# A change to a kernel

A Trainium2 kernel in Tile. Each change is traced through the code before it is run; then its result is given, and at the end why.

## The inputs

From the reference program:

~~~python
D_MODEL = 1024
BATCH = 1
SEQ = 512
DEPTH = 2
BLOCK_Q = 128
EPS = 1e-6
NEG_INF = -1e30
ROPE_THETA = 10000.0
MLA_HEADS = 8
MLA_Q_RANK = 256
MLA_KV_RANK = 128
MLA_NOPE = 64
MLA_ROPE = 32
MLA_QK = MLA_NOPE + MLA_ROPE
MLA_V = 64
SB_HEADS = 8
SB_DIM = 64
SB_WIDTH = SB_HEADS * SB_DIM
FOX_HEADS = 16
FOX_DIM = 64
FOX_WIDTH = FOX_HEADS * FOX_DIM
D_FF = ((8 * D_MODEL // 3 + 255) // 256) * 256
EVEN_IN = MLA_Q_RANK + MLA_KV_RANK + MLA_ROPE + 3 * SB_WIDTH
EVEN_OUT = MLA_HEADS * MLA_V + SB_WIDTH
ODD_IN = 3 * FOX_WIDTH + FOX_HEADS
ODD_OUT = FOX_WIDTH
DEPTH_2 = 1
N_MEM = 256
MLSTM_HEADS = 4
MLSTM_HEAD_DIM = D_MODEL // MLSTM_HEADS
MLSTM_DIM = MLSTM_HEADS * MLSTM_HEAD_DIM
MLSTM_CHUNK = 128
CONV_WIDTH = 4
SGU_GROUPS = 8
SGU_GROUP_DIM = D_MODEL // SGU_GROUPS
SGU_DIM = SGU_GROUPS * SGU_GROUP_DIM
SGU_CHUNK = 128
N_BRANCH = 2
IN_WIDTHS = (2 * MLSTM_DIM, MLSTM_DIM, MLSTM_DIM, MLSTM_HEADS, MLSTM_HEADS, SGU_DIM, SGU_DIM, N_BRANCH * D_MODEL)
def setup_inputs(seed=0):
    out = dict(first_inputs(seed))
    for name, value in second_inputs(seed + 1).items():
        if name != "x":
            out[name + "_2"] = value
    return out
def setup_inputs(seed=0):
    import zlib
    import numpy as np
    out = dict(_drawn_inputs(seed))
    spreads = {}
    factors = {'l0_mla_q_a_norm': 3.482,
     'l0_mla_q_norm': 2.677,
     'l0_mla_k_norm': 2.927,
     'norm_mix_g_2': 4.083,
     'b_gate_2': 8.0,
     'conv_b_2': 35.214,
     'mh_norm_g_2': 8.0,
     'sgu_norm_g_2': 5.923,
     'b_s_2': 5.2,
     'norm_x_g_2': 8.0,
     'norm_mem_g_2': 8.0,
     'norm_moe_g_2': 3.078,
     'b_rg_2': 29.988,
     'b_re_2': 19.912,
     'norm_f_g_2': 7.947}
    for name, (base, spread) in spreads.items():
        noise = np.random.default_rng([zlib.crc32(name.encode()), seed]).standard_normal(out[name].shape)
        drawn = base * np.exp(spread * noise) if base else spread * noise
        out[name] = __import__('jax').numpy.asarray(drawn.astype(out[name].dtype))
    for name, factor in factors.items():
        out[name] = (out[name] * factor).astype(out[name].dtype)
    return out
~~~

## The kernel

This version passes the check below. Parts that the changes do not touch are left out, as marked.

~~~python
from contextlib import ExitStack
import concourse.bass as bass
import concourse.tile as tile
from concourse import mybir
F32 = mybir.dt.float32
F32R = mybir.dt.float32r
BF = mybir.dt.bfloat16
I32 = mybir.dt.int32
U32 = mybir.dt.uint32
AF = mybir.ActivationFunctionType
ALU = mybir.AluOpType
AX = mybir.AxisListType
PSUM = bass.MemoryType.PSUM
D = 1024
# ... lines 15 to 22 left out
class K:
    def __init__(self, ctx, tc, a, o):
# ... lines 25 to 29 left out
        self.tmp = self.wstack.enter_context(tc.tile_pool(name="tmp", bufs=2))
        self.act = self.wstack.enter_context(tc.tile_pool(name="act", bufs=1))
        self.wp = self.wstack.enter_context(tc.tile_pool(name="wp", bufs=1))
        self.ps = e(tc.tile_pool(name="ps", bufs=4, space=PSUM))
# ... lines 34 to 48 left out
    def table(self, name):
        self.tc.keep_in_program_order(self.nc.scalar.preload_act_table_set(name))
    def at(self):
        return self.pa.tile([128, 512], F32, name="at", tag="at")
    def mm(self):
        return self.ps.tile([128, 512], F32, name="mm", tag="mm")
# ... lines 55 to 88 left out
        mt(ps, ahi, bhi, start=start, stop=False)
        mt(ps, ahi, blo, start=False, stop=False)
        mt(ps, alo, bhi, start=False, stop=stop)
    def ws(self, *args, **kw):
        for _ in self.ws_steps(*args, **kw):
            pass
    def ws_steps(self, src, nk, C, hT, evac, N=512):
        nj = C // 128
        ps = [None] * nj
        for piece in self.wload(src, nk, C):
# ... lines 99 to 108 left out
        for _ in self.ts_steps(*args, **kw):
            pass
    def ts_steps(self, src, nk, C, hT, evac, nt=4, first=False, last=False, whole=False, bank=None):
        ps = [None] * nt
# ... lines 113 to 121 left out
        for size in sizes:
            group = [kk for _ in range(size) for kk in next(pieces)]
            for t in range(nt):
                if group[0][0] == 0:
                    ps[t] = (bank or self.mm)()
                for k, hi, lo in group:
                    ah, al = hT(k)
                    sl = slice(t * 128, (t + 1) * 128)
# ... lines 130 to 135 left out
    def rstd(self, out, ss, n, act=False):
        nc = self.nc
        w = ss.shape[-1]
        P = ss.shape[0]
        v = self.tmp.tile([128, 8], F32, name="rs_v", tag="rs_v")[:P, :w]
        r = self.tmp.tile([128, 8], F32, name="rs_r", tag="rs_r")[:P, :w]
        q = self.tmp.tile([128, 8], F32, name="rs_q", tag="rs_q")[:P, :w]
        tt = nc.vector.tensor_tensor
        nc.vector.tensor_scalar(v, ss, 1.0 / n, EPS, op0=ALU.mult, op1=ALU.add)
        if act:
            nc.scalar.activation(r, v, AF.Ln)
            nc.scalar.activation(r, r, AF.Exp, scale=-0.5)
        else:
            nc.vector.tensor_scalar(r.bitcast(I32), v.bitcast(I32), -0.5, 1597463007.0, op0=ALU.mult, op1=ALU.add)
        for i in range(1 if act else 3):
            if w == 1:
                nc.vector.scalar_tensor_tensor(q, r, v, r, op0=ALU.mult, op1=ALU.mult)
            else:
                tt(out=q, in0=r, in1=r, op=ALU.mult)
                tt(out=q, in0=q, in1=v, op=ALU.mult)
            nc.vector.tensor_scalar(q, q, -0.5, 1.5, op0=ALU.mult, op1=ALU.add)
            tt(out=out if act or i == 2 else r, in0=r, in1=q, op=ALU.mult)
    def bcast(self, src, n, name, pool=None, tag=None, eng=None, bufs=1):
        t = (pool or self.tmp).tile([128, n], F32, name=name, tag=tag or name, bufs=bufs)
        (eng or self.nc.gpsimd).dma_start(t[:], bass.AP(tensor=src.tensor, offset=src.offset, ap=[[0, 128], [1, n]]))
        return t
    def norm_tile(self, src, gb, n=D, act=True):
        nc = self.nc
        xn = self.tmp.tile([128, D], F32, name="xn", tag="xn")[:, :n]
        ss = self.tmp.tile([128, 1], F32, name="ss", tag="ss", bufs=4)
        nc.scalar.activation(xn, src, AF.Square, accum_out=ss[:])
        rs = self.tmp.tile([128, 1], F32, name="rs", tag="rs", bufs=4)
# ... lines 168 to 170 left out
    def split_out(self, ps, hi, lo):
        self.nc.scalar.copy(hi, ps)
        self.nc.vector.tensor_tensor(out=lo, in0=ps, in1=hi.bitcast(F32), op=ALU.subtract)
# ... lines 174 to 193 left out
    def ffn(self, g, wgu, wdn):
        nc = self.nc
        gb = self.bcast(g, D, "gb")
        with self.tc.tile_pool(name="ff", bufs=1) as fp:
# ... lines 198 to 208 left out
            hT = self.norm_T(gb)
            for (b0, b1) in ((0, 6), (6, 11)):
                hs = []
                for b in range(b0, b1):
# ... lines 213 to 225 left out
                    if b == 0:
                        ps = [self.mm() for _ in range(4)]
                        for t in range(2):
                            sl = slice(t * 256, (t + 1) * 256)
                            for j in range(4):
                                js = slice(j * 128, (j + 1) * 128)
                                for k in range(8):
                                    bh, bl = hT(k)
                                    self.mm3(ps[j][:, sl], w0[k][0][:, js], w0[k][1][:, js], bh[:, sl], bl[:, sl], k == 0, k == 7)
                                if t == 1:
                                    evac(j, ps[j])
                    else:
                        self.ws(wgu[b], 8, 512, hT, evac)
                nk = 2 * (b1 - b0)
                for half in range(2):
                    def evac2(t, ps):
                        xs = self.x[:, t, half * 512:(half + 1) * 512]
                        nc.vector.tensor_tensor(out=xs, in0=xs, in1=ps[:], op=ALU.add)
                    self.ts(wdn[half][:, 2 * b0:2 * b1, :], nk, 512, lambda k: (hs[k][0][:], hs[k][1][:]), evac2, last=b0 > 0 and half == 1)
# ... lines 245 to 249 left out
    def attn_steps(self, pool, pairs):
        nc = self.nc
        po = {}
        def logits(s):
# ... lines 254 to 257 left out
            for h in range(2):
# ... lines 259 to 265 left out
                nc.scalar.activation(p[:, :n], ps[:, :n], AF.Exp, bias=nm[:], accum_out=l[:])
                nc.vector.reciprocal(l[:], l[:])
                nc.vector.tensor_scalar(p[:, :n], p[:, :n], l[:], None, op0=ALU.mult)
                out.append(p)
            return out
        def turn(s, ps):
            i = s % 4
            out = []
            for h, p in enumerate(ps):
# ... lines 275 to 280 left out
                out.append(pT)
            return out
        def values(s, pTs):
            v, ohi, olo = pairs[s // 4][3:]
            i = s % 4
            if i == 0:
                po[s // 4] = self.mm()
            o = po[s // 4]
            for h, pT in enumerate(pTs):
                for b in range(i + 1):
                    nc.tensor.matmul(o[h * 64:(h + 1) * 64, i * 128:(i + 1) * 128], v(h, b), pT[:, b * 128:(b + 1) * 128], start=b == 0, stop=b == i)
            if i == 3:
                self.split_out(o[:], ohi, olo)
        n = 4 * len(pairs)
        p = logits(0)
        for s in range(n):
            yield s
            pn = logits(s + 1) if s + 1 < n else None
            yield s
            pT = turn(s, p)
            yield s
            values(s, pT)
            p = pn
    def sb_head(self, pool, q, k, v, po):
        nc = self.nc
        sps = {}
        for kb in (3, 2, 1, 0):
            n = 512 - kb * 128
            z = self.mm()
# ... lines 310 to 325 left out
    def sincos(self, pool, pos, keep):
# ... lines 327 to 332 left out
        for i, f in enumerate(INV_FREQ):
# ... lines 334 to 377 left out
    def even_(self):
        nc, a, tc = self.nc, self.a, self.tc
        ex = tc.tile_pool
        hT = self.norm_T(self.bcast(a["l0_attn_norm"], D, "gb"), act=False)
# ... lines 382 to 391 left out
        self.table("natural_log_exp_and_others")
        with ex(name="e_act", bufs=1) as ea:
# ... lines 394 to 399 left out
            with ex(name="e_pre", bufs=1) as ep:
                qag = self.bcast(a["l0_mla_q_a_norm"], 256, "qag", ep)
                kvg = self.bcast(a["l0_mla_kv_a_norm"], 128, "kvg", ep)
                qg = self.bcast(a["l0_mla_q_norm"], 96, "qg", ep)
                kg = self.bcast(a["l0_mla_k_norm"], 96, "kg", ep)
# ... lines 405 to 413 left out
                def ev_a(t, ps):
# ... lines 415 to 418 left out
                    scr = ep.tile([128, 32], F32, name="scr", tag="scr", bufs=2)
                    nc.scalar.activation(scr[:], pj[:, 384:], AF.Square, accum_out=krs[:, t:t + 1])
                    nc.vector.tensor_tensor(out=krr[:, t, 64:], in0=pj[:, 384:], in1=kg[:, 64:], op=ALU.mult)
                    self.rope(ep, krr[:, t:t + 1, :], t, 1)
                self.ts(a["w_a"], 8, 416, hT, ev_a, first=True)
# ... lines 424 to 429 left out
                self.ws(a["w_sbk"], 8, 512, hT, lambda j, ps: self.copy(j, sk[:, j, :], ps[:]))
                for g in range(2):
                    def ev_uq(t, ps):
                        x = ep.tile([128, 4, 96], F32, name="qtm", tag="qtm", bufs=3)
                        sc = ep.tile([128, 4, 96], F32, name="qsc", tag="qsc", bufs=2)
                        ss = ep.tile([128, 4], F32, name="ss4", tag="ss4", bufs=2)
                        p3 = ps[:, :384].rearrange("p (h d) -> p h d", d=96)
                        nc.scalar.activation(sc[:], p3, AF.Square)
                        nc.scalar.copy(x[:], p3)
                        nc.vector.tensor_reduce(out=ss[:], in_=sc[:], op=ALU.add, axis=AX.X)
                        self.rstd(ss[:], ss[:], 96, True)
                        nc.gpsimd.tensor_tensor(out=x[:], in0=x[:], in1=qg[:, None, :].to_broadcast([128, 4, 96]), op=ALU.mult)
                        self.rope(ep, x[:], t, 4)
                        nc.vector.tensor_tensor(out=x[:], in0=x[:], in1=ss[:, :, None].to_broadcast([128, 4, 96]), op=ALU.mult)
                        self.heads_T(x, 4, 96, mq[:, 4 * g:4 * g + 4], t)
                    uq = self.ts_steps(a["w_uq"][g], 2, 384, lambda k: (cqh[:, k], cql[:, k]), ev_uq, bank=self.at)
                    def ev_kv(t, ps):
                        x = ep.tile([128, 4, 96], F32, name="ktm", tag="qtm", bufs=3)
                        sc = ep.tile([128, 4, 96], F32, name="ksc", tag="qsc", bufs=2)
                        ss = ep.tile([128, 4], F32, name="ss4", tag="ss4", bufs=2)
                        p3 = ps[:, :256].rearrange("p (h d) -> p h d", d=64)
                        nc.scalar.activation(sc[:, :, :64], p3, AF.Square)
                        nc.scalar.copy(x[:, :, :64], p3)
                        nc.vector.tensor_copy(mv[:, t, g * 256:(g + 1) * 256], ps[:, 256:])
                        nc.vector.tensor_reduce(out=ss[:], in_=sc[:, :, :64], op=ALU.add, axis=AX.X)
                        nc.vector.tensor_scalar(ss[:], ss[:], krs[:, t:t + 1], None, op0=ALU.add)
                        self.rstd(ss[:], ss[:], 96, True)
                        nc.gpsimd.tensor_tensor(out=x[:, :, :64], in0=x[:, :, :64], in1=kg[:, None, :64].to_broadcast([128, 4, 64]), op=ALU.mult)
                        nc.vector.tensor_tensor(out=x[:, :, :64], in0=x[:, :, :64], in1=ss[:, :, None].to_broadcast([128, 4, 64]), op=ALU.mult)
                        nc.gpsimd.tensor_tensor(out=x[:, :, 64:], in0=krr[:, t:t + 1, 64:].to_broadcast([128, 4, 32]), in1=ss[:, :, None].to_broadcast([128, 4, 32]), op=ALU.mult)
                        self.heads_T(x, 4, 96, mk[:, 4 * g:4 * g + 4], t)
                    ukv = self.ts_steps(a["w_ukv"][g], 1, 512, lambda k: (ckh[:, k], ckl[:, k]), ev_kv, bank=self.at)
                    if g == 0:
                        fill = self.ws_steps(a["w_sbq"], 8, 512, hT, ev_sq)
                    else:
                        fill = self.ts_steps(a["w_sbv"], 8, 512, hT, lambda t, ps: self.copy(t, sv[:, t, :], ps[:]))
                    for steps in (uq, ukv, fill):
                        for _ in steps:
                            pass
            ohi, olo = self.new_T()
            with ex(name="e_at", bufs=1) as ep:
# ... lines 471 to 473 left out
                steps = self.attn_steps(ep, pairs)
                for pr in range(4):
                    for s in steps:
                        if s == 4 * pr + 3:
                            break
                    po = self.mm()
# ... lines 480 to 482 left out
                    self.split_out(po[:], ohi[:, 4 + pr], olo[:, 4 + pr])
                for s in steps:
                    pass
        self.out_proj(a["l0_w_o"], [ohi[:, k] for k in range(8)], [olo[:, k] for k in range(8)])
    def odd(self):
        nc, a, tc = self.nc, self.a, self.tc
        self.table("natural_log_exp_and_others")
        hT = self.norm_T(self.bcast(a["l1_attn_norm"], D, "gb"))
        with tc.tile_pool(name="o_act", bufs=1) as oa:
            v = oa.tile([128, 4, D], F32, name="fv")
# ... lines 493 to 501 left out
            for b in range(2):
# ... lines 503 to 506 left out
                tm.append(t)
            def vproj(b, **kw):
                return self.ts_steps(a["w_fv"][b], 8, 512, hT, lambda t, ps: self.copy(t, v[:, t, b * 512:(b + 1) * 512], ps[:]), **kw)
            for _ in vproj(0, first=True):
                pass
            with tc.tile_pool(name="o_f", bufs=1) as of:
# ... lines 513 to 531 left out
                self.ws(a["w_f"], 8, 128, hT, ev_f)
# ... lines 533 to 536 left out
            with tc.tile_pool(name="o_at", bufs=1) as ep:
                qk = {}
                def proj(b):
                    for n in "qk":
                        qk[n, b] = ep.tile([128, 4, 512], F32, name="f" + n, tag="f" + n, bufs=2)
                    def ev(t, ps):
                        x = tm[t % 2]
                        ss = ep.tile([128, 8], F32, name="ss8", tag="ss8", bufs=2)
                        p3 = ps[:].rearrange("p (h d) -> p h d", d=64)
                        nc.scalar.activation(x[:, :, :64], p3, AF.Square)
                        nc.vector.tensor_reduce(out=ss[:], in_=x[:, :, :64], op=ALU.add, axis=AX.X)
                        self.rstd(ss[:], ss[:], 64, True)
                        nc.vector.tensor_tensor(out=x[:, :, :64], in0=p3, in1=ss[:, :, None].to_broadcast([128, 8, 64]), op=ALU.mult)
                        hs = slice(b * 4, b * 4 + 4)
                        nc.gpsimd.tensor_copy(x[:, 0:4, 64:65], dec[:, t, hs][:, :, None])
                        nc.gpsimd.tensor_copy(x[:, 4:8, 65:66], ndec[:, t, hs][:, :, None])
                        for i, (n, gg) in enumerate((("q", gq), ("k", gk))):
# ... lines 554 to 562 left out
                    return self.ts_steps(a["w_fqk"][b], 8, 512, hT, ev, whole=True)
# ... lines 564 to 569 left out
                for _ in proj(0):
# ... lines 571 to 578 left out
    def mixer(self):
        nc, a, tc = self.nc, self.a, self.tc
        g = nc.gpsimd
        tt = nc.vector.tensor_tensor
        stt = nc.vector.scalar_tensor_tensor
        self.table("natural_log_exp_and_others")
        hT = self.norm_T(self.bcast(a["m_norm_mix"], D, "gb"))
        with tc.tile_pool(name="m_act", bufs=1) as ma:
# ... lines 587 to 589 left out
            vb = ma.tile([128, 4, D], F32, name="vb")
# ... lines 591 to 604 left out
            for blk in range(2):
                self.ts(a["m_w_v"][blk], 8, 512, hT, lambda t, ps: self.copy(t, v[:, t, 2 * blk:2 * blk + 2, :256], ps[:].rearrange("p (h d) -> p h d", d=256)), first=blk == 0)
            with tc.tile_pool(name="m_if", bufs=1) as mi:
# ... lines 608 to 614 left out
                rs = mi.tile([4, 512], F32, name="reset")
# ... lines 616 to 621 left out
                g.memset(rs[:], 1.0)
                g.memset(rs[:].rearrange("p (c t) -> p c t", t=128)[:, :, 0:1], 0.0)
# ... lines 624 to 629 left out
                def ev_if(j, ps):
# ... lines 631 to 637 left out
                    nc.vector.tensor_tensor_scan(b[:], rs[:], z[:], 0.0, op0=ALU.mult, op1=ALU.add)
                    tt(out=R[0:4, :], in0=ig[:], in1=b[:], op=ALU.subtract)
                    for c in range(4):
                        sl = slice(c * 128, (c + 1) * 128)
                        e = slice(c * 128 + 127, c * 128 + 128)
                        nc.vector.tensor_tensor_scan(G[:, sl], zero[:, sl], R[0:4, sl], m[:, c:c + 1], op0=ALU.add, op1=ALU.max)
                        tt(out=m[:, c + 1:c + 2], in0=b[:, e], in1=G[:, e], op=ALU.add)
                    for c in range(4):
                        sl = slice(c * 128, (c + 1) * 128)
                        e = slice(c * 128 + 127, c * 128 + 128)
                        nG = mi.tile([4, 1], F32, name="nG", tag="nG", bufs=2)
                        nc.vector.tensor_scalar(nG[:], G[:, e], -1.0, None, op0=ALU.mult)
                        nc.scalar.activation(R[32:36, sl], G[:, sl], AF.Exp, bias=m[:, c:c + 1], scale=-1.0)
                        nc.scalar.activation(R[96:100, sl], R[0:4, sl], AF.Exp, bias=nG[:])
# ... lines 652 to 664 left out
                self.ws(a["m_w_if"], 8, 128, hT, ev_if)
            self.table("exp_and_others")
            mw = tc.tile_pool(name="m_w", bufs=1)
            self.mark("m.conv")
            with mw as mp:
                def conv(dst, blk):
                    def ev(j, ps):
                        T = blk * 4 + j
                        f = T % 8
                        ac = mp.tile([128, 512], F32, name="ac", tag="ac", bufs=2)
# ... lines 675 to 677 left out
                        th = mp.tile([128, 512], F32, name="th", tag="th", bufs=2)
                        nc.scalar.activation(th[:], ac[:], AF.Tanh)
                        stt(dst[:, :, f, :], th[:].rearrange("p (c t) -> p c t", t=128), 1.0, ac[:].rearrange("p (c t) -> p c t", t=128), op0=ALU.add, op1=ALU.mult)
                    self.ws(a["m_w_qk"][blk], 8, 512, hT, ev)
# ... lines 682 to 684 left out
                mhg = self.bcast(a["m_mh_norm"], D, "gb2", mp)
                nc.vector.tensor_scalar(mhg[:], mhg[:], 0.25, None, op0=ALU.mult)
                for c in range(4):
                    num = mp.tile([128, 4, 257], F32, name="num", tag="num", bufs=1)
                    ss = mp.tile([128, 4], F32, name="mss", tag="mss", bufs=2)
                    for h in range(4):
# ... lines 691 to 693 left out
                        E = mp.tile([128, 128], F32, name="E", tag="E", bufs=3)
# ... lines 695 to 709 left out
                        if c < 3:
# ... lines 711 to 713 left out
                            kw = mp.tile([128, 256], F32, name="kw", tag="kw", bufs=2)
# ... lines 715 to 722 left out
                        sq = mp.tile([128, 256], F32, name="msq", tag="kw", bufs=2)
                        nc.scalar.activation(sq[:], num[:, h, :256], AF.Square, accum_out=ss[:, h:h + 1])
                    r = mp.tile([128, 4], F32, name="mr", tag="mr", bufs=2)
                    r2 = mp.tile([128, 4], F32, name="mr2", tag="mr2", bufs=2)
# ... lines 727 to 731 left out
                    tt(out=ss[:], in0=ss[:], in1=r2[:], op=ALU.mult)
                    self.rstd(r2[:], ss[:], 256)
# ... lines 734 to 737 left out
                def gelu2(x, ps, th):
                    nc.scalar.copy(x, ps)
                    nc.scalar.activation(th, ps, AF.Square)
# ... lines 741 to 745 left out
                for blk in range(2):
                    def ev_sv(t, ps):
                        th = mp.tile([128, 512], F32, name="th", tag="th", bufs=2)
                        gelu2(vb[:, t, blk * 512:(blk + 1) * 512], ps[:], th[:])
                    self.ts(a["m_w_sv"][blk], 8, 512, hT, ev_sv)
                self.mark("m.sgu")
                sgg = self.bcast(a["m_sgu_norm"], D, "gb")
                for t in range(4):
                    xs = vb[:, t, :]
                    sc = self.tmp.tile([128, D], F32, name="xn", tag="xn")
                    s1 = mp.tile([128, 1], F32, name="sgs", tag="sgs", bufs=2)
                    s2 = mp.tile([128, 1], F32, name="sgr", tag="sgr", bufs=2)
                    nc.scalar.activation(sc[:], xs, AF.Square, scale=0.5, accum_out=s1[:])
                    self.rstd(s2[:], s1[:], D)
                    nc.vector.tensor_scalar(s2[:], s2[:], 0.5, None, op0=ALU.mult)
                    stt(xs, xs, s2[:], sgg[:], op0=ALU.mult, op1=ALU.mult)
                wsT = mp.tile([128, 8, 128], F32, name="wsT", tag="num", bufs=1)
# ... lines 763 to 766 left out
                mk = mp.tile([128, 128], F32, name="keep", tag="E", bufs=3)
# ... lines 768 to 775 left out
                for blk in range(2):
                    def ev_u(t, ps):
                        th = mp.tile([128, 512], F32, name="th", tag="th", bufs=2)
                        x = mp.tile([128, 512], F32, name="ux", tag="ac", bufs=2)
# ... lines 780 to 782 left out
                    self.ts(a["m_w_u"][blk], 8, 512, hT, ev_u)
                def gate(w, dst, bias, after=None):
                    for blk in range(2):
                        if bias is not None:
                            gb = self.bcast(bias[blk * 512:(blk + 1) * 512], 512, *(("gb2", mp) if blk else ("gb",)))
                        def ev(t, ps):
                            th = mp.tile([128, 512], F32, name="th", tag="th", bufs=2)
# ... lines 790 to 798 left out
                        self.ts(w[blk], 8, 512, hT, ev, last=after is not None)
# ... lines 800 to 804 left out
                for blk, old in enumerate(("kT", "va")):
# ... lines 806 to 811 left out
            self.cross_mem(ma.tile([128, 2, D], F32, name="mem", tag="C"))
            self.out_proj(a["m_w_out"], *[[yT[k // 4][:, i, k % 4] for k in range(8)] for i in range(2)])
    def cross_mem(self, mem):
        nc, a = self.nc, self.a
        self.table("natural_log_exp_and_others")
# ... lines 817 to 821 left out
        gm = self.bcast(a["x_norm_mem"], D, "gb2", xm)
# ... lines 823 to 825 left out
    def cross(self, n1, n2, n3):
        nc, a, tc = self.nc, self.a, self.tc
        tt = nc.vector.tensor_tensor
        with tc.tile_pool(name="x_act", bufs=1) as xa:
            kT = xa.tile([128, 8, 256], F32, name="xkT")
            v = xa.tile([128, 2, D], F32, name="xv")
# ... lines 832 to 838 left out
            self.pieces, self.rings, self.next_piece = [], [], 0
# ... lines 840 to 842 left out
            self.ring(n1, "ring1", side="right")
            self.mark("x.q")
            hT = self.norm_T(self.bcast(a["x_norm_x"], D, "gb"))
            for b in range(2):
                self.ws(a["x_w_q"][b], 8, 512, hT, lambda j, ps: self.copy(j, qT[:, 4 * b + j, :], ps[:]))
            ohi, olo = self.new_T()
            self.mark("x.attn")
            def logits(s):
# ... lines 851 to 857 left out
                p = xa.tile([128, 256], F32, name="xp", tag="xp", bufs=5)
                l = xa.tile([128, 1], F32, name="xl", tag="xl", bufs=4)
                nc.scalar.activation(p[:], ps[:, :256], AF.Exp, bias=nm[:], scale=0.0625, accum_out=l[:])
# ... lines 861 to 863 left out
            def values(s, p):
                h, i = s // 4, s % 4
                if i == 0:
                    po[h] = [self.mm(), self.mm()]
# ... lines 868 to 870 left out
                pT = xa.tile([128, 256], F32, name="xpT", tag="xp", bufs=5)
# ... lines 872 to 875 left out
                if i == 3:
                    for d in range(2):
                        self.split_out(po[h][d][:], ohi[:, 2 * h + d], olo[:, 2 * h + d])
            po = {}
            p = [logits(0)]
            for s in range(16):
                if s < 15:
                    p.append(logits(s + 1))
                values(s, p[s])
        self.ring(n2, "ring2", side="right")
        self.out_proj(a["x_w_o"], [ohi[:, k] for k in range(8)], [olo[:, k] for k in range(8)])
    def piece(self):
        i = self.next_piece
        if i >= len(self.order):
            return
        self.next_piece += 1
        i %= self.total
        for n, pool in self.rings:
            if i < n:
                break
            i -= n
        t = pool.tile([128, 2, D], F32, name="ring", tag="ring", bufs=n)
        p, r = self.order[self.next_piece - 1]
        src = self.a["e_w13"][p, r] if r < 8 else self.a["e_w2"][p, r - 8]
        self.nc.sync.dma_start(t[:].rearrange("p a b -> p (a b)"), src.rearrange("p a b -> p (a b)") if r < 8 else src.rearrange("p f h c -> p (f h c)"))
        self.pieces.append(t)
    def expert_regs(self, j):
        sl = lambda b: self.regs[0:1, b:b + 16][:, bass.ds(j, 1)]
        sp = [mybir.EngineType.SP]
        return (self.nc.values_load(sl(1), engines=sp, min_val=0, max_val=15),
                self.nc.values_load(sl(17), engines=sp, min_val=0, max_val=1))
    def load_one(self, t, reg, r):
        if r < 4:
            s = self.a["e_w13"][bass.ds(reg[0], 1), 2 * r:2 * r + 2, :, bass.ds(reg[1], 1), :].rearrange("a k p b f -> p (a k b) f")
# ... lines 910 to 918 stand in the diff
            self.piece()
    def moe(self, out):
        nc, a, tc = self.nc, self.a, self.tc
        g = nc.gpsimd
        tt = nc.vector.tensor_tensor
        stt = nc.vector.scalar_tensor_tensor
        ts = nc.vector.tensor_scalar
        red = nc.vector.tensor_reduce
        e = self.ctx.enter_context
        T, E = 64, 32
        ma = e(tc.tile_pool(name="moe_a", bufs=1, side="right"))
        code = ma.tile([128, 4, E], F32, name="code")
        gate = ma.tile([128, 4, E // 2, 3], F32, name="gate")
        ohb = ma.tile([128, 16, E + 1], BF, name="ohb")
        regs = ma.tile([128, 49], I32, name="regs")
# ... lines 934 to 941 left out
        slot = ma.tile([128, 4, E], F32, name="slot")
# ... lines 943 to 945 left out
        def gather(sel, early=False):
            xe = []
            def rows(ps, k0, ts_, flat=False):
                for k in range(2):
                    ks = slice((k0 + k) * 128, (k0 + k + 1) * 128)
# ... lines 951 to 954 left out
            if early:
                for k0 in (0, 2):
                    first.append(self.at())
                    rows(first[-1], k0, (0, 1), True)
                yield xe
            for k0 in range(0, 8, 2):
# ... lines 961 to 966 left out
                xe.append(xp.tile([128, 2, 256], F32, name="xe", tag="xe", bufs=4))
                for k in range(2):
                    o, col = ps[:, k * 256:(k + 1) * 256], gc[:, k0 + k:k0 + k + 1]
                    if k0 % 4:
                        ts(xe[-1][:, k, :], o, col, None, op0=ALU.mult)
                    else:
                        nc.scalar.mul(xe[-1][:, k, :], o, col)
                yield xe
        with tc.tile_pool(name="moe_r", bufs=1, side="right") as mr:
            def T_(shape, name, dt=F32):
                return mr.tile(shape, dt, name=name)
            bias = self.bcast(a["e_b"], 36, "e_bias", mr)
# ... lines 979 to 981 left out
            rs = T_([128, 4], "rs")
# ... lines 983 to 991 left out
            for t in range(4):
                xt = self.x[:, t, :]
                ss = mr.tile([128, 1], F32, name="ss", tag="ss", bufs=4)
                hT = mr.tile([128, 8, 128], F32, name="rhT", tag="rhT", bufs=2)
                for k0 in (0, 4):
# ... lines 997 to 999 left out
                    self.copy(k0 // 4 if t < 2 else 0, hT[:, k0:k0 + 4, :], pt[:].rearrange("p (k c) -> p k c", c=128))
                nc.scalar.activation(sel[:].rearrange("p t a s -> p (t a s)"), xt, AF.Square, accum_out=ss[:])
                self.rstd(rs[:, t:t + 1], ss[:], D, True)
                ps = self.at()
                for k in range(8):
                    nc.tensor.matmul(ps[:, :36], hT[:, k, :], wr[:, k, :], start=k == 0, stop=k == 7)
                stt(L[:, t, :], ps[:, :36], rs[:, t:t + 1], bias[:], op0=ALU.mult, op1=ALU.add)
            self.wstack.close()
            hx = e(tc.tile_pool(name="moe_h", bufs=1, reuse_waits="tile"))
            xp = e(tc.tile_pool(name="moe_x", bufs=1, reuse_waits="tile"))
            hs = [[hx.tile([128, D], F32R, name=f"h{n}{t}") for n in "hl"] for t in range(4)]
            for t in range(4):
                xt, (hh, hl) = self.x[:, t, :], hs[t]
                nc.scalar.copy(hh[:], xt)
                g.tensor_tensor(out=hl[:], in0=xt, in1=hh[:].bitcast(F32), op=ALU.subtract)
            self.ring(self.n3, "ring3")
# ... lines 1016 to 1037 left out
            with tc.high_priority(offset=200):
                steps = gather(lambda t: sel[:, t].rearrange("p a s -> p (a s)"), True)
                for r in (slice(0, 2), slice(2, 4)):
                    choose(r)
                    pr = self.mm()
# ... lines 1043 to 1048 left out
                    xe = next(steps)
# ... lines 1050 to 1063 left out
            tt(out=dn[:], in0=dn[:], in1=rs[:], op=ALU.mult)
            tt(out=e2[:], in0=e2[:], in1=rs[:], op=ALU.mult)
# ... lines 1066 to 1068 left out
            nc.vector.tensor_copy(gate[:, :, :, 2], bc(rs, E // 2))
# ... lines 1070 to 1073 left out
        self.table("silu_and_others")
        mp = e(tc.tile_pool(name="moe_w", bufs=1, side="right", reuse_waits="tile"))
        self.mp, self.xp = mp, xp
        def hidden(pg, pu, gs, r):
            sg = mp.tile([128, 512], F32, name="sg", tag="sgm", bufs=1)
# ... lines 1079 to 1081 left out
        def turn(sg):
            pt = self.mm()
            for f in range(4):
                pe.transpose(pt[:, f * 128:(f + 1) * 128], sg[:, f * 128:(f + 1) * 128], self.ident[:])
            hT = mp.tile([128, 4, 128], F32, name="hT", tag="hT", bufs=1)
            nc.scalar.copy(hT[:].rearrange("p f s -> p (f s)"), pt[:])
            return hT
        def scatter(sel, cols, n):
            pt = self.tr()
            for t in range(4):
                pe.transpose(pt[:, t * 128:(t + 1) * 128], sel(t).bitcast(F32), self.ident[:])
            sT = mp.tile([128, 512], F32R, name="sT", tag="sT", bufs=2)
            nc.scalar.copy(sT[:], pt[:])
            pc = self.tr()
            for t in range(4):
                pe.matmul(pc[:, :n], sel(t).bitcast(F32), cols(t), start=t == 0, stop=t == 3)
# ... lines 1098 to 1118 stand in the diff
            pr_ = mp.tile([128, 4, E], F32, name="pr_j", tag="pr_j", bufs=1)
            cj = mp.tile([128, 4], F32, name="c_j", tag="c_j", bufs=1)
            gj = mp.tile([128, 4, 2], F32, name="g_j", tag="g_j", bufs=1)
            o3 = oh[:, None, :E].to_broadcast([128, 4, E])
            tt(out=pr_[:], in0=code[:], in1=o3, op=ALU.mult)
            red(out=cj[:], in_=pr_[:], op=ALU.add, axis=AX.X)
            ts(cj[:], cj[:], oh[:, E:E + 1], None, op0=ALU.subtract)
            for t in range(4):
                tt(out=pr_[:, t].rearrange("p (a b) -> p a b", b=2), in0=gate[:, t, :, 0:2], in1=oh[:, :E].rearrange("p (a b) -> p a b", b=2), op=ALU.mult)
            red(out=gj[:, :, 0], in_=pr_[:], op=ALU.add, axis=AX.X)
            nc.vector.tensor_copy(gj[:, :, 1], gate[:, :, 0, 2])
            sel = ma.tile([128, 4, 128], F32R, name="sel_j", tag="sel", bufs=1)
            tt(out=sel[:], in0=cj[:, :, None].to_broadcast([128, 4, 128]), in1=io[:, None, :].to_broadcast([128, 4, 128]), op=ALU.is_equal)
            xe = []
            for i in range(2):
                xs = mp.tile([128, 512], F32, name="xs_j", tag=("yh", "yl")[i], bufs=1)
                ps = self.at()
                sl = slice(i * 512, (i + 1) * 512)
                for t in range(4):
                    pe.matmul(ps[:], sel[:, t, :], hs[t][0][:, sl], start=t == 0, stop=False)
                    pe.matmul(ps[:], sel[:, t, :], hs[t][1][:, sl], start=False, stop=t == 3)
                self.copy(i, xs[:], ps[:])
                pt = self.tr()
                for k in range(4):
                    pe.transpose(pt[:, k * 128:(k + 1) * 128], xs[:, k * 128:(k + 1) * 128], self.ident[:])
                k4 = slice(4 * i, 4 * i + 4)
                xe.append(xp.tile([128, 4, 128], F32, name="xe_j", tag="xe", bufs=4))
                tt(out=xe[i][:], in0=pt[:].rearrange("p (k s) -> p k s", s=128), in1=gc[:, k4, None].to_broadcast([128, 4, 128]), op=ALU.mult)
            return (xe,) + scatter(lambda t: sel[:, t, :], lambda t: gj[:, t, :], 2)
        def block(rows, weights):
            xe, sT, gs = rows
            pg, pu = self.mm(), self.mm()
            for k in range(0, 8, 2):
                w = weights(k // 2)
                for kk in range(2):
                    for o, c in ((pg, 0), (pu, 512)):
                        pe.matmul(o[:], xe[k // 4][:, k % 4 + kk, :], w[:, kk, c:c + 512], start=k + kk == 0, stop=k + kk == 7)
            sg = hidden(pg, pu, gs[:, 0:1], gs[:, 1:2])
            hT = turn(sg)
            ys = []
            for i in range(2):
                py = self.mm()
                w = weights(4 + i)[:].rearrange("p a (b c) -> p (a b) c", c=512)
                for f in range(4):
                    pe.matmul(py[:], hT[:, f, :], w[:, f], start=f == 0, stop=f == 3)
                ys.append(split_y(i, py))
            return sT, ys
        def split():
            h = E // 2
            w = mp.tile([128, 4, E], F32, name="sp_w", tag="sgm", bufs=1)
            few = mp.tile([128, 2, h], F32, name="sp_q", tag="pr_j", bufs=1)
# ... lines 1170 to 1183 left out
            w2 = w[:, :, :h]
            stt(w2, s1, 1.0, few[:, 0:1].to_broadcast([128, 4, h]), op0=ALU.is_ge, op1=ALU.mult)
            tt(out=s1, in0=s1, in1=w2, op=ALU.add)
            ts(w2, s2, 1.0, 64.0, op0=ALU.is_ge, op1=ALU.mult)
            ts(w[:, :, h:], s2, 64.0, -128.0, op0=ALU.is_gt, op1=ALU.mult)
            tt(out=s2, in0=s2, in1=w2, op=ALU.add)
            tt(out=s2, in0=s2, in1=w[:, :, h:], op=ALU.add)
        def further():
            q = xp.tile([128, 16, E], F32, name="ov_q", tag="xe", bufs=4)[:]
            tmp = mp.tile([128, 5, E], F32, name="ov", tag="pr_j", bufs=1)[:]
# ... lines 1194 to 1217 left out
        def take():
            w = self.pieces.pop(0)
            return w
# ... lines 1221 to 1228 left out
        def pair(P, sel):
            sT, gs = scatter(lambda t: sel[:, t, P % 2], lambda t: gate[:, t, P, :], 3)
            if P < 2:
                nc.vector.tensor_copy(gs[T:, 0:1], gs[T:, 1:2])
            else:
                ts(gs[:, 1:2], gs[:, 1:2], gs[:, 0:1], second[:, P:P + 1], op0=ALU.subtract, op1=ALU.mult)
                tt(out=gs[:, 0:1], in0=gs[:, 0:1], in1=gs[:, 1:2], op=ALU.add)
            return sT, gs
        def parts(P):
            if P < 2:
                return [(0, T, slice(0, 1)), (T, T, slice(1, 2))]
            x = nc.values_load(regs[0:1, 33 + P:34 + P], engines=[mybir.EngineType.PE], min_val=0, max_val=1)
            return [(0, 32, bass.ds(x, 1)), (32, 32, slice(0, 1)), (64, 64, slice(1, 2))]
        last = iter(())
        def over():
            ws = [self.place() for _ in range(2)]
            n_over = nc.values_load(regs[0:1, 0:1], min_val=0, max_val=15)
            with tc.For_i(0, n_over, 1) as j:
                reg = self.expert_regs(j)
# ... lines 1248 to 1254 stand in the diff
                self.final(out)
            self.mark(f"moe{Q}.{pr}")
            runs = parts(P)
            pg, pu = self.mm(), self.mm()
            for k in range(8):
                next(last, None)
                w = take()
                for o, c in ((pg, 0), (pu, 512)):
                    for s0, n, h in runs:
                        pe.matmul(o[s0:s0 + n, :], xe[k // 2][:, k % 2, 128 * pr + s0:128 * pr + s0 + n], w[:, h, c:c + 512], start=k == 0, stop=k == 7)
                self.piece()
                if not pr and k in (0, 2, 4):
                    next(steps, None)
                if P == 0 and k == 6:
# ... lines 1269 to 1274 stand in the diff
            if pr and Q < 7:
                next(steps)
            if P < 15:
                cols = pair(P + 1, sel)
            if P == 0:
                split()
# ... lines 1281 to 1298 stand in the diff
        over()
    def place(self):
        n, pool = self.rings[0]
        return pool.tile([128, 2, D], F32, name="ring", tag="ring", bufs=n)
    def final(self, out):
        nc, mp = self.nc, self.mp
# ... lines 1305 to 1326 stand in the diff
                    nc.scalar.mul(o, o, rs[:, t:t + 1])
                else:
                    nc.vector.tensor_scalar(o, o, rs[:, t:t + 1], None, op0=ALU.mult)
                (nc.sync if t % 2 else nc.scalar).dma_start(self.o_out[t], o)
    def out_proj(self, w, hi, lo):
        self.mark("out_proj")
        for half in range(2):
            def ev(t, ps):
                xs = self.x[:, t, half * 512:(half + 1) * 512]
                self.nc.vector.tensor_tensor(out=xs, in0=xs, in1=ps[:], op=ALU.add)
            self.ts(w[half], 8, 512, lambda k: (hi[k], lo[k]), ev, last=half == 1)
TWO_PI = 6.283185307179586
PI_LO = 3.1415925
ROUND = 12582912.0
CW = [6.28125, 0.0019350051879882812, 3.0199159819e-07]
INV_FREQ = [1.0, 0.5623413324356079, 0.3162277638912201, 0.17782793939113617, 0.10000000149011612, 0.05623413249850273,
            0.03162277489900589, 0.017782794311642647, 0.009999999776482582, 0.005623413249850273, 0.003162277629598975,
            0.0017782794311642647, 0.0010000000474974513, 0.000562341301701963, 0.0003162277571391314, 0.00017782794020604342]
def pack(i):
    import numpy as np
    w = {}
    def blk(m, c):
        k, f = m.shape
        return np.ascontiguousarray(m.reshape(k // 128, 128, f // c, c).transpose(2, 1, 0, 3))
# ... lines 1351 to 1356 left out
    u = i["l0_mla_w_kv_up"].reshape(128, 2, 4, 2, 64).transpose(0, 1, 3, 2, 4).reshape(128, 1024)
    w["w_ukv"] = blk(u, 512)
    for l in ("l0", "l1"):
        g, u = i[l + "_w_gate"], i[l + "_w_up"]
        gu = np.stack([g.reshape(1024, 11, 256), u.reshape(1024, 11, 256)], 2).reshape(1024, 11 * 512)
# ... lines 1362 to 1368 left out
    z = np.zeros((1024, 28), np.float32)
    w["m_w_if"] = blk(np.concatenate([win[:, 4096:4100], z, win[:, 4100:4104], np.zeros((1024, 92), np.float32)], 1), 128)[0]
# ... lines 1371 to 1374 left out
    w["m_conv_w"] = np.ascontiguousarray(i["conv_w_2"][0].reshape(4, 16, 128).transpose(2, 1, 0))
    w["m_conv_b"] = np.ascontiguousarray(i["conv_b_2"][0].reshape(16, 128).T)
    w["m_w_sT"] = np.ascontiguousarray(i["w_s_2"][0].transpose(2, 0, 1))
    w["m_b_sT"] = np.ascontiguousarray(i["b_s_2"][0].T)
    w["m_b_if"] = np.ascontiguousarray(i["b_if_2"])
    w["m_b_gate"] = np.ascontiguousarray(i["b_gate_2"])
    w["m_norm_mix"] = np.ascontiguousarray(i["norm_mix_g_2"])
    w["m_mh_norm"] = np.ascontiguousarray(i["mh_norm_g_2"])
    w["m_sgu_norm"] = np.ascontiguousarray(i["sgu_norm_g_2"])
    w["x_w_q"] = blk(i["w_xq_2"][0], 512)
    w["x_w_k"] = blk(i["w_xkv_2"][0][:, :1024], 512)
    w["x_w_v"] = blk(i["w_xkv_2"][0][:, 1024:], 512)
    w["x_w_o"] = blk(i["w_xo_2"][0], 512)
    w["x_mem"] = np.ascontiguousarray(i["mem_2"])
    w["x_norm_x"] = np.ascontiguousarray(i["norm_x_g_2"])
    w["x_norm_mem"] = np.ascontiguousarray(i["norm_mem_g_2"])
    w["e_norm_c"] = np.ascontiguousarray(i["norm_moe_g_2"].reshape(8, 128).T)
    w["norm_f"] = np.ascontiguousarray(i["norm_f_g_2"])
    w["e_b"] = np.concatenate([i["b_rg_2"][0], i["b_re_2"][0]])
# ... lines 1394 to 1401 stand in the diff
    w["w_f"] = blk(np.pad(win[:, 3072:], ((0, 0), (0, 112))), 128)[0]
    for n in ("l1_fox_f_bias", "l1_fox_q_norm", "l1_fox_k_norm", "x", "positions", "l0_attn_norm", "l0_mla_q_a_norm", "l0_mla_kv_a_norm", "l0_mla_q_norm", "l0_mla_k_norm", "l0_ffn_norm", "l1_attn_norm", "l1_ffn_norm"):
        w[n] = np.ascontiguousarray(i[n])
    return w
def build(ctx, tc, a, out):
    k = K(ctx, tc, a, out)
    nc = tc.nc
    x3 = a["x"][0].rearrange("(t p) d -> p t d", p=128)
    for t in range(4):
        nc.sync.dma_start(k.x[:, t, :], x3[:, t, :])
    k.even()
    k.ffn(a["l0_ffn_norm"], a["l0_w_gu"], a["l0_w_dn"])
    k.odd()
    k.ffn(a["l1_ffn_norm"], a["l1_w_gu"], a["l1_w_dn"])
    k.mixer()
    k.cross(7, 1, 8)
    k.moe(out)
def kernel(**inputs):
    import numpy as np
    import concourse.bacc as bacc
    from concourse.bass_utils import run_bass_kernel_spmd
    arrays = pack({n: np.asarray(v) for n, v in inputs.items()})
    nc = bacc.Bacc("TRN2", target_bir_lowering=False, num_devices=1)
    a = {n: nc.dram_tensor(n, v.shape, mybir.dt.from_np(v.dtype), kind="ExternalInput").ap() for n, v in arrays.items()}
    out = nc.dram_tensor("out", (1, S, D), F32, kind="ExternalOutput").ap()
# ... lines 1427 to 1430 left out
~~~

## The check

Each version is built for the chip and then run in the instruction-level simulator with its race detector on. The run must end, and the outputs must be finite and agree with the reference within bounds. A version can fail by a data race, a semaphore race, a deadlock, NaN or inf, wrong values, a read of memory that it has not written, or a refusal by the build. The simulator fills memory that was never written with NaN and refuses most reads of bytes that still belong to an earlier tile. Tile gives a tile its slot at its first write; tiles of one tag take their slots in the order in which the code first writes them, while other ready work may be reordered; a deadlock over slots is found when the kernel is built. The race detector takes semaphore waits and drains, with what follows from them, as order. Queue order serves between TensorE's matmuls and transposes, except in the row-tile case below; on another engine it does not order a compute instruction's write after an earlier compute instruction's read, whatever the distance. It also counts as data races, when nothing orders them, two engines on one PSUM bank and 32-partition quadrant, reads included; two matmuls from different row tiles of one tiling mode into one bank and quadrant; and two Pool instructions in which different Q7 cores both read or both write the same 16 partitions, the cores being counted from each operand's start partition. A wait on an engine's compute instruction covers its earlier compute instructions. Most reads of SBUF or PSUM bytes last written under another tensor's name are refused, padding included.

## Change 1, to the kernel above

~~~diff
--- before.py
+++ after.py
@@ -910,9 +910,9 @@
             self.nc.sync.dma_start(t[:], s)
         else:
             t4 = t[:].rearrange("p a (b c) -> p (a b) c", c=512)
-            for f in range(2):
-                s = self.a["e_w2"][bass.ds(reg[0], 1), 2 * (r - 4) + f, :, :, bass.ds(reg[1], 1), :].rearrange("a p f b c -> p (a f b) c")
-                self.nc.sync.dma_start(t4[:, 2 * f:2 * f + 2], s)
+            for q in range(2):
+                s = self.a["e_w2"][bass.ds(reg[0], 1), 2 * (r - 4) + q, :, :, bass.ds(reg[1], 1), :].rearrange("a p f b c -> p (a f b) c")
+                self.nc.sync.dma_start(t4[:, :, q * 256:(q + 1) * 256], s)
     def ring(self, n, name, **kw):
         self.rings.append((n, self.ctx.enter_context(self.tc.tile_pool(name=name, bufs=1, **kw))))
         for i in range(n):
@@ -1098,21 +1098,26 @@
             gs = mp.tile([128, 3], F32, name="gs", tag="gs", bufs=2)
             nc.vector.tensor_copy(gs[:, :n], pc[:, :n])
             return sT, gs
+        def new_y(i):
+            return [mp.tile([128, 512], F32R, name=f"y{n}{i}", tag=f"y{n}" if i == 0 else t, bufs=1) for n, t in (("h", "hT"), ("l", "sgm"))]
         def split_y(i, py):
-            y = [mp.tile([128, 512], F32R, name=f"y{n}{i}", tag=f"y{n}" if i == 0 else t, bufs=1) for n, t in (("h", "hT"), ("l", "sgm"))]
+            y = new_y(i)
             self.split_out(py[:], y[0][:], y[1][:])
-            return y
-        def combine(sT, ys, i0=0):
-            for i, (yh, yl) in enumerate(ys, i0):
-                sl = slice(i * 512, (i + 1) * 512)
+            return slice(i * 512, (i + 1) * 512), y[0][:], y[1][:]
+        def quarters(y):
+            sl, yh, yl = y
+            return [(slice(sl.start + c, sl.start + c + 256), yh[:, c:c + 256], yl[:, c:c + 256]) for c in (0, 256)]
+        def combine(sT, ys):
+            for sl, yh, yl in ys:
                 for t in range(4):
                     ps = self.tr()
+                    o = ps[:, :sl.stop - sl.start]
                     s_ = sT[:, t * 128:(t + 1) * 128]
-                    pe.matmul(ps[:], s_, yh[:], start=True, stop=False)
-                    pe.matmul(ps[:], s_, yl[:], start=False, stop=True)
+                    pe.matmul(o, s_, yh, start=True, stop=False)
+                    pe.matmul(o, s_, yl, start=False, stop=True)
                     xs = self.x[:, t, sl]
-                    tt(out=xs, in0=xs, in1=ps[:], op=ALU.add)
-                    yield
+                    tt(out=xs, in0=xs, in1=o, op=ALU.add)
+                    yield t, sl
         def block_rows(j):
             oh = mp.tile([128, E + 1], F32, name="oh_j", tag="oh_j", bufs=1)
             nc.vector.tensor_copy(oh[:, None, :], ohb[:, bass.ds(j, 1), :])
@@ -1248,7 +1253,8 @@
                 def dynamic(r):
                     self.load_one(ws[r % 2], reg, r)
                     return ws[r % 2]
-                self.finish(combine(*block(block_rows(j), dynamic)))
+                sT, ys = block(block_rows(j), dynamic)
+                self.finish(combine(sT, ys[:1] + quarters(ys[1])), 0)
         for P in range(16):
             Q, pr = P // 2, P % 2
             if P == 15:
@@ -1269,6 +1275,8 @@
                     cols = pair(0, sel)
             sT, gs = cols
             sg = hidden(pg, pu, gs[:, 0:1], gs[:, 2:3])
+            if P == 15:
+                self.table("natural_log_exp_and_others")
             if pr and Q < 7:
                 xe = next(steps)
             hT = turn(sg)
@@ -1281,18 +1289,26 @@
             if not pr and Q < 7:
                 sel, steps = quad(Q + 1)
             ys = []
-            for i in range(2):
-                py = self.mm()
-                for f0 in (0, 2):
-                    w = take()[:].rearrange("p f (h c) -> p f h c", c=512)
-                    for f in range(2):
-                        for s0, n, h in runs:
-                            pe.matmul(py[s0:s0 + n, :], hT[:, f0 + f, s0:s0 + n], w[:, f, h], start=f0 + f == 0, stop=f0 + f == 3)
-                    self.piece()
-                ys.append(split_y(i, py))
-                if P == 15:
-                    self.finish(combine(sT, ys[i:], i), i)
-            last = combine(sT, ys)
+            for q in range(4):
+                i, c = q // 2, slice(q % 2 * 256, q % 2 * 256 + 256)
+                if q % 2 == 0:
+                    py = self.mm()
+                w = take()[:].rearrange("p a (b h c) -> p (a b) h c", h=2, c=256)
+                for f in range(4):
+                    for s0, n, h in runs:
+                        pe.matmul(py[s0:s0 + n, c], hT[:, f, s0:s0 + n], w[:, f, h], start=f == 0, stop=f == 3)
+                self.piece()
+                if P == 15 and q > 1:
+                    if q == 2:
+                        y = new_y(1)
+                    yc = slice(i * 512 + c.start, i * 512 + c.stop), y[0][:, c], y[1][:, c]
+                    self.split_out(py[:, c], yc[1], yc[2])
+                    self.finish(combine(sT, [yc]), q - 1)
+                elif q % 2:
+                    ys.append(split_y(i, py))
+                    if P == 15:
+                        self.finish(combine(sT, ys), 0)
+            last = combine(sT, ys) if P < 15 else iter(())
             if P == 1:
                 further()
         self.mark("moe.over")
@@ -1305,22 +1321,22 @@
         rows = [self.place(), self.place()]
         self.o_rows = [rows[t // 2][:, t % 2] for t in range(4)]
         self.o_out = out[0].rearrange("(t p) d -> t p d", p=128)
-        self.o_gb = [self.bcast(self.a["norm_f"][i * 512:(i + 1) * 512], 512, "fgb", self.xp, "xe", bufs=4) for i in range(2)]
-        self.o_ss = mp.tile([128, 2, 4], F32, name="fss")
+        self.o_gb = self.bcast(self.a["norm_f"], D, "ring", self.rings[0][1], "ring", bufs=self.rings[0][0])
+        self.o_ss = mp.tile([128, 3, 4], F32, name="fss")
         self.tmp = mp
-    def finish(self, steps, i0=0):
+    def finish(self, steps, i):
         nc, ss = self.nc, self.o_ss
-        for n, _ in enumerate(steps):
-            i, t = i0 + n // 4, n % 4
-            sl = slice(i * 512, (i + 1) * 512)
+        for n, (t, sl) in enumerate(steps):
+            i += n in (4, 8)
             xs = self.x[:, t, sl]
-            scr = self.mp.tile([128, 512], F32, name="fscr", tag="sgm", bufs=1)
-            nc.scalar.activation(scr[:], xs, AF.Square, accum_out=ss[:, i, t:t + 1])
-            nc.gpsimd.tensor_tensor(out=self.o_rows[t][:, sl], in0=xs, in1=self.o_gb[i][:], op=ALU.mult)
-        if i == 1:
+            scr = self.xp.tile([128, 512], F32, name="fscr", tag="xe", bufs=4)
+            nc.scalar.activation(scr[:, :sl.stop - sl.start], xs, AF.Square, accum_out=ss[:, i, t:t + 1])
+            nc.gpsimd.tensor_tensor(out=self.o_rows[t][:, sl], in0=xs, in1=self.o_gb[:, sl], op=ALU.mult)
+        if i == 2:
             rs = self.mp.tile([128, 4], F32, name="frs", tag="frs", bufs=1)
             nc.vector.tensor_tensor(out=rs[:], in0=ss[:, 0], in1=ss[:, 1], op=ALU.add)
-            self.rstd(rs[:], rs[:], D)
+            nc.vector.tensor_tensor(out=rs[:], in0=rs[:], in1=ss[:, 2], op=ALU.add)
+            self.rstd(rs[:], rs[:], D, True)
             for t in range(4):
                 o = self.o_rows[t]
                 if t == 1:
@@ -1394,8 +1410,8 @@
     w["e_w_r"] = blk(np.concatenate([i["w_rg_2"][0], i["w_re_2"][0]], 1), 36)[0]
     w13 = np.stack([i["w1_2"][0], i["w3_2"][0]], 2).reshape(16, 2, 8, 128, 1024)
     w["e_w13"] = np.ascontiguousarray(w13.transpose(0, 2, 3, 1, 4))
-    w2 = i["w2_2"][0].reshape(16, 2, 2, 2, 128, 2, 512)
-    w["e_w2"] = np.ascontiguousarray(w2.transpose(0, 5, 2, 4, 3, 1, 6)).reshape(16, 4, 128, 2, 2, 512)
+    w2 = i["w2_2"][0].reshape(16, 2, 4, 128, 4, 256)
+    w["e_w2"] = np.ascontiguousarray(w2.transpose(0, 4, 3, 2, 1, 5))
     win = i["l1_w_in"]
     w["w_fqk"] = blk(np.stack([win[:, :1024].reshape(1024, 4, 256), win[:, 1024:2048].reshape(1024, 4, 256)], 2).reshape(1024, 2048), 512)
     w["w_fv"] = blk(win[:, 2048:3072], 512)
~~~

### Trace

1. Hunks in order.
   - `load_one`: the `e_w2` source now has a quarter index, and the destination is `t4[:, :, q * 256:(q + 1) * 256]`.
   - `new_y` is split out of `split_y`, with the same tags: yh/yl for i=0, hT/sgm for i=1, all `bufs=1`. `split_y` returns (slice, hi, lo). `quarters` and `combine` take a variable width on a `tr()` bank and yield `t, sl`.
   - `over`: one half plus two quarters go to `finish(..., 0)`.
   - P == 15 switches to table `natural_log_exp_and_others` after `hidden`.
   - The down projection runs as four quarters, two to a `py` bank. At P == 15 quarters 2 and 3 are split and combined one at a time.
   - `final`: `o_gb` is one [128, 1024] tile in the ring tag, and `o_ss` is [128, 3, 4].
   - `finish`: scratch moves to tag xe, there are three partial sums, and `rstd` runs with `act=True`.
   - `pack`: `e_w2` becomes (16, 4, 128, 4, 2, 256).

2. Weight layout. `reshape(16, 2, 4, 128, 4, 256)` is pair, expert, f chunk, p, quarter, column. After `transpose(0, 4, 3, 2, 1, 5)` it is pair, quarter, p, f, expert, column. One piece is 4·2·256 = 2048 floats a partition, which fills [128, 2, 1024]. `take()` views 1024 as b=2, h=2, c=256; the strides are a=1024 and b=512, so (a b) merges to f = 0..3. `w[:, f, h]` is [128, 1, 256] against an output of [n, 256]. There are still four w2 pieces per pair, so the order of 12 is kept.

3. `load_one`, r=4: q=0 and 1 read quarters 0 and 1. r=5 reads `2 * 1 + q` = 2 and 3. Each source is [1, 128, 4, 1, 256], giving [128, 4, 256], and each lands in columns 0..255 or 256..511 of every f row of 512. `block` reads `w[:, f]` as [128, 512], which is consistent.

4. PSUM bits. Quarters 0 and 1 share one `py` bank. Quarter 1's `start=f == 0` clears the bank's bits in its quadrants, but quarter 0's group is already closed. The Trainium skill's PSUM page says `first_mm` clears bits and leaves data. Runs at s0 = 0, 32 and 64 cover separate quadrants. The values of quarter 0 survive.

5. P < 15, by hand. q=0: `py = self.mm()`, matmuls into columns 0..255. q=1: columns 256..511, then `split_y(0, py)` into yh/yl. q=2: new `py`. q=3: `split_y(1, py)` takes tags hT and sgm. Its first write comes after the last reader of `hT`, the q=3, f=3 matmul. The slot hands over with no loop.

6. P == 15, by hand. q=0 and q=1 are as before, then `finish(combine(sT, ys), 0)`. At q=2, `py = self.mm()` and twelve matmuls (4 f by 3 runs) read `hT[:, f, s0:s0 + n]`. Then `y = new_y(1)` and `self.split_out(py[:, c], yc[1], yc[2])` with c = 0..255. The first operation is `scalar.copy` into `y[0][:, 0:256]`, the first write of a tile with tag "hT" and one slot. Who holds that slot? `turn` made `hT = mp.tile([128, 4, 128], F32, name="hT", tag="hT", bufs=1)`.

7. Is that tile finished at this point? No. At q=3 the loop runs `pe.matmul(py[s0:s0 + n, c], hT[:, f, s0:s0 + n], w[:, f, h], ...)` again with the same `hT`. Its release depends on all of its accessors, the q=3 matmuls included. So the copy of q=2 has to come after the q=3 matmuls.

8. Could the q=3 matmuls simply be scheduled ahead of that copy, as ready work? They write `py[:, 256:512]`, and `py` is made only when `q % 2 == 0`, so it is the same [128, 512] F32 tile of 2048 bytes, exactly one bank. The copy reads `py[:, 0:256]`, which is the same bank and the same quadrants. ScalarE and TensorE there would be a bank collision, and Tile orders any pair of two engines on one bank of a tensor in program order, disjoint columns or not. The copy stands first in the code, so the q=3 matmuls depend on it, and likewise on the `vector.tensor_tensor` subtract that reads `py[:, c]`.

9. The cycle is: copy(q=2) needs the hT slot; the slot needs the q=3 matmuls; these need copy(q=2) to have left the bank. Does a second slot open it? The tag has `bufs=1` in both places. Does another name replace `hT` in between? The printed loop body assigns none. The subtract also reads `hi`, which the blocked copy writes, so it is stuck too. Nothing breaks the cycle, and it needs no particular timing.

10. The other tag, sgm: `sg` is last read by `turn`'s transposes before q=0, and `finish` no longer uses sgm. `y[1]` could get its slot. Only hT is affected.

11. Ring slots in `final`: rows take two, `o_gb` one and `over` two, out of ring1's seven. With 16 slots and 192 pieces, the last ring1 holders are pieces 176..182; 176..179 are consumed in P=14 and 180 as P=15's first `take()`. Five slots come free without waiting on later tiles.

12. `finish` counters: P=15 uses i = 0, then 1, then 2. In `over` n runs 0..11, with steps at 4 and 8 giving 0, 1, 2. The last value 2 triggers `rstd` in both. All three rows of `o_ss` are written before the sums. Scratch on xe is [128, 512], which matches xe's 512 floats. These parts would give correct values.

13. Weighing: the layout, widths and sums hold. The fault met first is the slot cycle at P == 15, q == 2. It is certain on every schedule, because the slot release and the bank order point opposite ways. The forecast is that scheduling stops with a deadlock over tag "hT" when the kernel is built.

Verdict before the run: it deadlocks (chance of passing: 5 in 100).

### Result

The version deadlocked.

~~~text
DeadlockException: Deadlock detected!
Tile yh1_19587 (needed by I-19589, InstTensorCopy from kernel.py::172) is waiting for a slot of tag 'hT' of pool 'moe_w' (bufs=1); all of that tag's slots are held by hT_19515.
If the tiles on a line above must be live at the same time, raise bufs= for their tag or give some of them another tag.
  line 1443, in kernel: with tile.TileContext(nc) as tc, ExitStack() as ctx:
~~~

## Trying a fix

Step 9 already found this cycle: "yh1_19587" is the tile of new_y(1), its writer "I-19589" waits for the one slot of 'hT', and holder "hT_19515" is still needed by quarter 3. The tags yh and yl are free after finish(combine(sT, ys), 0).

~~~diff
--- before.py
+++ after.py
@@ -1301,5 +1301,5 @@
                 if P == 15 and q > 1:
                     if q == 2:
-                        y = new_y(1)
+                        y = new_y(0)
                     yc = slice(i * 512 + c.start, i * 512 + c.stop), y[0][:, c], y[1][:, c]
                     self.split_out(py[:, c], yc[1], yc[2])
~~~

With new_y(0) the copy of quarter 2 waits only for the combine matmuls of the first half, and its subtract for the low half's readers. All stand earlier in the code, so quarter 3 can follow. Both tiles are already [128, 512], so no space is added, and the output slices still use i = 1. The risk is a hidden second fault in the ring slots, the table switch or the left-out lines. Chance of passing: 84 in 100.

The patched version passed the check.

The run confirms that tags yh and yl end the cycle; it was not run on a chip. The patch cures the fault and keeps the quarters. The split of the second half waits for the first half's combine matmuls. The forecast's "waits only for the combine matmuls" leaves out the quarter 2 matmuls that write `py[:, c]`. The other `split_y(1, ...)` calls follow the last reader of `hT` and need no mend.

## Why change 1 failed

Two rules of Tile decide the case. A slot is freed only after all accessors of its holder, and two engines on one PSUM bank of a tensor are kept in program order, disjoint columns or not. The message confirms the wait for the slot; the readers and the bank edge come from the printed code. Before the change, `split_y(i, py)` for i == 1 came after every matmul that read `hT`.

On a chip. The build stops while the instructions are being ordered, so no program exists and nothing reaches a chip.

The trace in hindsight. The forecast was right. Steps 6 to 9 decided it, and they hold. Step 11 rests on the left-out `order` and `total` for its 192 pieces and 16 slots, though 7 + 1 + 8 gives 16. The pass of the patched version supports the weight layout, the ring slots and the three partial sums of steps 2, 3, 11 and 12, which that version keeps. No second fault showed.

To carry over. When a step that reused a single slot after a tile's last reader is split into parts, check that the first part does not write the new tile while a later part still reads the old one, and whether a shared PSUM bank stops those reads from moving ahead.
